# MoE expert jobs: new order of gate, up and down pieces, with the down projections taken two blocks at a time and a double-buffered hidden product

A Trainium2 kernel in raw Bass, reviewed for correctness before it was run.

## The reference

~~~python
import math
import jax, jax.numpy as jnp
from jax import lax
import numpy as np
D_MODEL = 1024
BATCH = 1
SEQ = 256
DEPTH = 2
D_MIX = D_MODEL
D_MLSTM = D_MIX // 2
D_SB = D_MIX - D_MLSTM
H_MLSTM = 4
DH_MLSTM = D_MLSTM // H_MLSTM
H_SB = 8
DH_SB = D_SB // H_SB
CONV_K = 4
MLSTM_CHUNK = 64
SB_BLOCK = 128
P_IN = 4 * D_MLSTM + 2 * H_MLSTM + 3 * D_SB
D_FF_DENSE = 2752
N_EXPERTS = 8
TOP_K = 2
D_FF_EXPERT = 3584
N_DENSE_LAYERS = (DEPTH + 1) // 2
N_MOE_LAYERS = DEPTH // 2
EPS = 1e-6
M_INIT = -1e30
kernel_name = 'hybrid_mlstm_stickbreak_moe'
def _rmsnorm(x, g):
    xf = x.astype(jnp.float32)
    y = xf * lax.rsqrt(jnp.mean(xf * xf, axis=-1, keepdims=True) + EPS)
    return (y * g.astype(jnp.float32)).astype(x.dtype)
def _headwise_rmsnorm(x, g, n_heads):
    B, S, D = x.shape
    xf = x.astype(jnp.float32).reshape(B, S, n_heads, D // n_heads)
    y = xf * lax.rsqrt(jnp.mean(xf * xf, axis=-1, keepdims=True) + EPS)
    return y.reshape(B, S, D) * g.astype(jnp.float32)
def _to_heads(x, n_heads):
    B, S, D = x.shape
    return x.reshape(B, S, n_heads, D // n_heads).transpose(0, 2, 1, 3)
def _from_heads(x):
    B, H, S, dh = x.shape
    return x.transpose(0, 2, 1, 3).reshape(B, S, H * dh)
def _split_columns(proj):
    widths = (D_MLSTM, D_MLSTM, D_MLSTM, D_MLSTM, H_MLSTM, H_MLSTM, D_SB, D_SB, D_SB)
    out = []
    off = 0
    for w in widths:
        out.append(proj[..., off:off + w])
        off += w
    return out
def _causal_conv_silu(x, w, b):
    S = x.shape[1]
    xp = jnp.pad(x, ((0, 0), (CONV_K - 1, 0), (0, 0)))
    y = b
    for tap in range(CONV_K):
        y = y + xp[:, tap:tap + S, :] * w[tap]
    return jax.nn.silu(y)
def _mlstm_chunkwise(q, k, v, i_pre, f_pre):
    B, H, S, DH = q.shape
    L = MLSTM_CHUNK
    NC = S // L
    q = q.astype(jnp.float32)
    k = k.astype(jnp.float32) * (DH ** -0.5)
    v = v.astype(jnp.float32)
    log_i = i_pre.astype(jnp.float32)
    log_f = jax.nn.log_sigmoid(f_pre.astype(jnp.float32))
    def to_chunks(a):
        return jnp.moveaxis(a.reshape(B, H, NC, L, *a.shape[3:]), 2, 0)
    qc, kc, vc = to_chunks(q), to_chunks(k), to_chunks(v)
    ic, fc = to_chunks(log_i), to_chunks(log_f)
    causal = jnp.tril(jnp.ones((L, L), dtype=bool))
    def step(carry, inp):
        C, n, m = carry
        q_, k_, v_, i_, lf = inp
        b = jnp.cumsum(lf, axis=-1)
        d = b[..., :, None] - b[..., None, :] + i_[..., None, :]
        d = jnp.where(causal, d, -jnp.inf)
        inter = b + m[..., None]
        m_t = jnp.maximum(inter, jnp.max(d, axis=-1))
        w = jnp.exp(d - m_t[..., None])
        s = jnp.einsum('bhtd,bhsd->bhts', q_, k_) * w
        a_inter = jnp.exp(inter - m_t)
        num = a_inter[..., None] * jnp.einsum('bhtd,bhde->bhte', q_, C) + jnp.einsum('bhts,bhse->bhte', s, v_)
        den = a_inter * jnp.einsum('bhtd,bhd->bht', q_, n) + jnp.sum(s, axis=-1)
        h = num / jnp.maximum(jnp.abs(den), jnp.exp(-m_t))[..., None]
        b_last = b[..., -1]
        g = b_last[..., None] - b + i_
        m_new = jnp.maximum(b_last + m, jnp.max(g, axis=-1))
        decay = jnp.exp(b_last + m - m_new)
        wk = jnp.exp(g - m_new[..., None])[..., None] * k_
        C_new = decay[..., None, None] * C + jnp.einsum('bhsd,bhse->bhde', wk, v_)
        n_new = decay[..., None] * n + jnp.sum(wk, axis=2)
        return (C_new, n_new, m_new), h
    init = (jnp.zeros((B, H, DH, DH), jnp.float32),
            jnp.zeros((B, H, DH), jnp.float32),
            jnp.full((B, H), M_INIT, jnp.float32))
    _, hc = lax.scan(step, init, (qc, kc, vc, ic, fc))
    return jnp.moveaxis(hc, 0, 2).reshape(B, H, S, DH)
def _stick_breaking_attention(q, k, v):
    B, H, S, DH = q.shape
    scale = DH ** -0.5
    outs = []
    for blk in range(S // SB_BLOCK):
        t0 = blk * SB_BLOCK
        t1 = t0 + SB_BLOCK
        q_blk = q[:, :, t0:t1].astype(jnp.float32)
        k_blk = k[:, :, :t1].astype(jnp.float32)
        v_blk = v[:, :, :t1].astype(jnp.float32)
        z = jnp.einsum('bhtd,bhsd->bhts', q_blk, k_blk) * scale
        t_idx = t0 + jnp.arange(SB_BLOCK)[:, None]
        s_idx = jnp.arange(t1)[None, :]
        strict = s_idx < t_idx
        log_beta = jax.nn.log_sigmoid(z)
        log_rest = jnp.where(strict, jax.nn.log_sigmoid(-z), 0.0)
        rev = lax.cumsum(log_rest, axis=3, reverse=True)
        after = jnp.pad(rev[..., 1:], ((0, 0), (0, 0), (0, 0), (0, 1)))
        a = jnp.exp(jnp.where(strict, log_beta + after, -jnp.inf))
        outs.append(jnp.einsum('bhts,bhse->bhte', a, v_blk))
    return jnp.concatenate(outs, axis=2)
def _hybrid_mixer(h, w_in, b_igate, b_fgate, conv_w, conv_b, g_mlstm, g_sb, w_out):
    proj = h @ w_in
    q_m, k_m, v_m, o_m, i_pre, f_pre, q_s, k_s, v_s = _split_columns(proj)
    qk = _causal_conv_silu(jnp.concatenate([q_m, k_m], axis=-1), conv_w, conv_b)
    q_m, k_m = qk[..., :D_MLSTM], qk[..., D_MLSTM:]
    i_h = (i_pre + b_igate).transpose(0, 2, 1)
    f_h = (f_pre + b_fgate).transpose(0, 2, 1)
    h_m = _mlstm_chunkwise(_to_heads(q_m, H_MLSTM), _to_heads(k_m, H_MLSTM),
                           _to_heads(v_m, H_MLSTM), i_h, f_h)
    h_m = jax.nn.sigmoid(o_m.astype(jnp.float32)) * _headwise_rmsnorm(_from_heads(h_m), g_mlstm, H_MLSTM)
    h_s = _stick_breaking_attention(_to_heads(q_s, H_SB), _to_heads(k_s, H_SB), _to_heads(v_s, H_SB))
    h_s = _headwise_rmsnorm(_from_heads(h_s), g_sb, H_SB)
    mixed = jnp.concatenate([h_m, h_s], axis=-1).astype(h.dtype)
    return (mixed @ w_out).astype(h.dtype)
def _swiglu(h, w_gate, w_up, w_down):
    return (jax.nn.silu(h @ w_gate) * (h @ w_up)) @ w_down
def _moe_swiglu(h, w_router, w_gate, w_up, w_down):
    logits = (h @ w_router).astype(jnp.float32)
    top_val, top_idx = lax.top_k(logits, TOP_K)
    top_w = jax.nn.softmax(top_val, axis=-1)
    combine = jnp.sum(jax.nn.one_hot(top_idx, N_EXPERTS, dtype=jnp.float32) * top_w[..., None], axis=-2)
    combine = combine.astype(h.dtype)
    out = jnp.zeros_like(h)
    for e in range(N_EXPERTS):
        out = out + combine[..., e:e + 1] * _swiglu(h, w_gate[e], w_up[e], w_down[e])
    return out
def setup_inputs(seed: int = 0) -> dict:
    key = jax.random.key(seed)
    ks = jax.random.split(key, 20)
    f32 = jnp.float32
    nrm = lambda k, shape, fan_in: jax.random.normal(k, shape, f32) * (fan_in ** -0.5)
    return {
        'x': jax.random.normal(ks[0], (BATCH, SEQ, D_MODEL), f32),
        'norm_mix_g': 1.0 + 0.02 * jax.random.normal(ks[1], (DEPTH, D_MODEL), f32),
        'w_in': nrm(ks[2], (DEPTH, D_MODEL, P_IN), D_MODEL),
        'b_igate': 0.1 * jax.random.normal(ks[3], (DEPTH, H_MLSTM), f32),
        'b_fgate': 3.0 + 3.0 * jax.random.uniform(ks[4], (DEPTH, H_MLSTM), f32),
        'conv_w': nrm(ks[5], (DEPTH, CONV_K, 2 * D_MLSTM), CONV_K),
        'conv_b': 0.02 * jax.random.normal(ks[6], (DEPTH, 2 * D_MLSTM), f32),
        'g_mlstm': 1.0 + 0.02 * jax.random.normal(ks[7], (DEPTH, D_MLSTM), f32),
        'g_sb': 1.0 + 0.02 * jax.random.normal(ks[8], (DEPTH, D_SB), f32),
        'w_out': nrm(ks[9], (DEPTH, D_MIX, D_MODEL), D_MIX),
        'norm_ffn_g': 1.0 + 0.02 * jax.random.normal(ks[10], (DEPTH, D_MODEL), f32),
        'ffn_w_gate': nrm(ks[11], (N_DENSE_LAYERS, D_MODEL, D_FF_DENSE), D_MODEL),
        'ffn_w_up': nrm(ks[12], (N_DENSE_LAYERS, D_MODEL, D_FF_DENSE), D_MODEL),
        'ffn_w_down': nrm(ks[13], (N_DENSE_LAYERS, D_FF_DENSE, D_MODEL), D_FF_DENSE),
        'w_router': nrm(ks[14], (N_MOE_LAYERS, D_MODEL, N_EXPERTS), D_MODEL),
        'moe_w_gate': nrm(ks[15], (N_MOE_LAYERS, N_EXPERTS, D_MODEL, D_FF_EXPERT), D_MODEL),
        'moe_w_up': nrm(ks[16], (N_MOE_LAYERS, N_EXPERTS, D_MODEL, D_FF_EXPERT), D_MODEL),
        'moe_w_down': nrm(ks[17], (N_MOE_LAYERS, N_EXPERTS, D_FF_EXPERT, D_MODEL), D_FF_EXPERT),
        'norm_final_g': 1.0 + 0.02 * jax.random.normal(ks[18], (D_MODEL,), f32),
    }
def reference(x, norm_mix_g, w_in, b_igate, b_fgate, conv_w, conv_b, g_mlstm, g_sb, w_out,
              norm_ffn_g, ffn_w_gate, ffn_w_up, ffn_w_down, w_router, moe_w_gate, moe_w_up,
              moe_w_down, norm_final_g):
    h = x
    for layer in range(DEPTH):
        y = _rmsnorm(h, norm_mix_g[layer])
        h = h + _hybrid_mixer(y, w_in[layer], b_igate[layer], b_fgate[layer], conv_w[layer],
                              conv_b[layer], g_mlstm[layer], g_sb[layer], w_out[layer])
        y = _rmsnorm(h, norm_ffn_g[layer])
        j = layer // 2
        if layer % 2 == 0:
            h = h + _swiglu(y, ffn_w_gate[j], ffn_w_up[j], ffn_w_down[j])
        else:
            h = h + _moe_swiglu(y, w_router[j], moe_w_gate[j], moe_w_up[j], moe_w_down[j])
    return _rmsnorm(h, norm_final_g)
_drawn_inputs = setup_inputs
def setup_inputs(seed=0):
    import zlib
    import numpy as np
    out = dict(_drawn_inputs(seed))
    spreads = {}
    factors = {'b_igate': 38.205,
     'conv_b': 3.439,
     'g_mlstm': 2.902,
     'norm_final_g': 8.381,
     'g_sb': 3.972,
     'norm_ffn_g': 3.289}
    for name, (base, spread) in spreads.items():
        noise = np.random.default_rng([zlib.crc32(name.encode()), seed]).standard_normal(out[name].shape)
        drawn = base * np.exp(spread * noise) if base else spread * noise
        out[name] = __import__('jax').numpy.asarray(drawn.astype(out[name].dtype))
    for name, factor in factors.items():
        out[name] = (out[name] * factor).astype(out[name].dtype)
    return out
~~~

## The kernel before

This version passed the check below.

Parts that the change does not touch are left out, as marked.

~~~python
from contextlib import ExitStack
import concourse.bass as bass
from concourse import mybir
F32 = mybir.dt.float32
F32R = mybir.dt.float32r
BF16 = mybir.dt.bfloat16
I32 = mybir.dt.int32
U32 = mybir.dt.uint32
ALU = mybir.AluOpType
ACT = mybir.ActivationFunctionType
AX = mybir.AxisListType
P = 128
TT = 2
D = 1024
KC = D // P
DEPTH = 2
HM, DHM = 4, 128
HS, DHS = 8, 64
CONV_K = 4
DM = HM * DHM
GATES = 4 * DM
SBC = GATES + 2 * HM
FG = HM * KC
F_DENSE = 2752
F_EXPERT = 3584
E = 8
FB = 512
NEG = -1e30
EPS = 1e-6
NRAW = 6
NSPLIT = 3
PIECE = 2048
QS, KS, VS, QM, KM, VM, OM = range(7)
BLOCKS = 7
FIRST_COLUMN = [SBC, SBC + 512, SBC + 1024, 0, DM, 2 * DM, 3 * DM]
OUT_PIECES = (2, 3, 0, 1)
MIX_PIECES = 2 * BLOCKS + 4
DENSE_FULL = F_DENSE // FB
TAIL = F_DENSE - DENSE_FULL * FB
FFN_PIECES = 6 * DENSE_FULL + 3
EB = F_EXPERT // FB
JOB_PIECES = 6 * EB
MIX_BASE = [0, MIX_PIECES + FFN_PIECES]
FFN_BASE = MIX_PIECES
MOE_BASE = 2 * MIX_PIECES + FFN_PIECES
SLOTS = 96
EXTRA = 5
HEAD_BANK = (4, 5, 0, 1)
GATHER_BANK = (2, 3, 4, 6)
BEFORE_X, BEFORE_CHOICES, BEFORE_SLOTS = 37, (4, 10), 4
WIDE = 64
ROUTE_ACT = 6
JOBS = E + EXTRA
def gate_piece(f, half):
    return half if f == 0 else 4 + 6 * (f - 1) + half
def down_piece(f, half, blocks):
    return 8 + 6 * f + half if f < blocks - 1 else 6 * blocks - 2 + half
class Loop:
    def __init__(self):
        self.reg, self.per = None, {}
    def at(self, kind, value):
        return value if self.reg is None else self.reg * self.per[kind] + value
DUMP = E * P
def trunk(nc, x, w_in, b_igate, b_fgate, conv_w, conv_b, g_mlstm, g_sb, w_out,
          norm_ffn_g, ffn_w_gate, ffn_w_up, ffn_w_down, w_router, moe_w_gate, moe_w_up,
          moe_w_down, norm_final_g, w_gates, gx_columns, conv_columns, out):
    max_rows = nc.dram_tensor("max_rows", (DEPTH, HM, TT * P), F32, kind="Internal").ap()
    x_by_slot = nc.dram_tensor("x_by_slot", (DUMP + 2 * TT * P, D), F32, kind="Internal").ap()
    o_by_slot = nc.dram_tensor("o_by_slot", ((E - 1) * P, D), F32, kind="Internal").ap()
    with ExitStack() as ctx:
        def sb(name, shape, dt=F32):
            return ctx.enter_context(nc.sbuf_tensor(name, shape, dt))
        def sem(name):
            return ctx.enter_context(nc.semaphore(name))
# ... lines 75 to 82 left out
        with nc.sbuf_tensor("shift", [P, HM, 384], F32) as shift:
# ... lines 84 to 88 left out
        with nc.sbuf_tensor("sticks", [P, 1664], F32R) as sticks:
# ... lines 90 to 141 left out
        ps = ctx.enter_context(nc.psum_tensor("ps", [P, 8, 512], F32))
# ... lines 143 to 151 left out
        unused = [v.rearrange("p (t d) -> p t d", t=TT) for v in
                  (scratch[:, 1536:1792], scratch[:, 1792:2048], more[:, 1152:1408], more[:, 1408:])]
        silu = scratch[:, 0:1024]
        prod = scratch[:, 1024:2048]
        slots = more[:, 0:TT * P].rearrange("p (a t) -> p a t", a=2)
        o_hi, o_lo = hid_hi[:, 0, 512:], hid_lo[:, 0, 512:]
        o_plain = silu[:, 512:]
        rows = [y[0:HM, r // 2, 256 * (r % 2):256 * (r % 2) + 256] for r in range(4)]
        rows += [om[0:HM, r // 2, 256 * (r % 2):256 * (r % 2) + 256] for r in range(4)]
        diag = more[:, 1152:1152 + TT * P].rearrange("p (t n) -> p t n", t=TT)
        xT_f = qkc
        def later_keys(part, a):
            step = 768 * part + 384 * a + 256 + P
            return bass.AP(no_keys.tensor, no_keys.offset, [no_keys.ap[0], (step, 2), (1, P)])
        def column_half(v, i, c):
            return v[:, i, :].rearrange("p (k n) -> p k n", k=2)[:, :, 512 * c:512 * c + 512]
        def token_scale(v):
            return rb[:].rearrange("p (o t) -> p o t", o=1).to_broadcast([P, v, TT * P])
        def turned(s, half, c):
            bank = (0 if (s, half) == (ROUTE_SEAM, 1) else 2) + c // 2
            return ps[:, bank, TT * P * (c % 2):TT * P * (c % 2 + 1)]
        def first_rows(k):
            return ps[:, GATHER_BANK[k // 2], P * (k % 2):P * (k % 2) + SLOTS]
        scaled_h = vs
        def slot_columns(v):
            return v.rearrange("p (c t) -> p c t", t=P)[:, :, 0:SLOTS]
        x_slots = qkc[:, 0:4, :].rearrange("p c t -> p (c t)")
        extra = om[:, 0, 0:48].rearrange("p (i e) -> p i e", e=E)
        where = om[:, 0, 64:64 + 8 * TT * E].rearrange("p (i t e) -> p i t e", t=TT, e=E)
        o_rows = vm[:].rearrange("p t h d -> p (t h d)")[:, 0:D].rearrange("p (b c) -> p b c", b=2)
        picked = [[v.rearrange("p c t -> p (c t)") for v in pair]
                  for pair in ((qsT[:], ksT[:]), (vs[:], om[:]))]
        arrived = [sem(f"arrived{i}") for i in range(NRAW)]
        hi_ready = sem("hi_ready")
        lo_ready = sem("lo_ready")
        piece_used = sem("piece_used")
        x_in = [sem("x_in0"), sem("x_in1")]
        small_in = sem("small_in")
# ... lines 190 to 313 left out
        Y_ROUTE, Y_FINAL = 8, 10
        MIX_SEAM, FFN_SEAM, ROUTE_SEAM = (0, 2), 1, 3
        PER_JOB = {"piece": JOB_PIECES, "block": EB, "job": 1, "tile": TT, "half": 2, "stored": 16,
                   "part": 2 * TT}
        @block.sync
        def _(sp):
            loop = Loop()
            def load(i, parts):
                if loop.reg is not None or i >= NRAW:
                    sp.wait_ge(lo_ready, loop.at("piece", i - NRAW + 1))
                for place, src in parts:
                    sp.dma_start(place, src).then_inc(arrived[i % NRAW], 16)
            def cols(i, w, half, c0, n=FB):
                v = raw[:, i % NRAW, :].rearrange("p (k n) -> p k n", k=4)
                rows_ = w[half * 512:(half + 1) * 512, bass.ds(c0, n)]
                load(i, [(v, rows_.rearrange("(k p) n -> p k n", p=P))])
            def two_rows(i, w, r0):
                v = raw[:, i % NRAW, :].rearrange("p (k n) -> p k n", k=2)
                load(i, [(v, w[bass.ds(r0, 256), :].rearrange("(k p) n -> p k n", p=P))])
# ... lines 333 to 373 left out
            with sp.Fori(0, DENSE_FULL - 1) as r:
                loop.reg, loop.per = r, {"piece": 6}
                for half in range(2):
                    cols(n + 4 + half, wg, half, (r + 1) * FB)
                for half in range(2):
                    cols(n + 6 + half, wu, half, (r + 1) * FB)
                for half in range(2):
                    two_rows(n + 8 + half, wd, r * FB + 256 * half)
            loop.reg = None
            n += 6 * DENSE_FULL - 2
# ... lines 384 to 390 left out
            for half in range(2):
                two_rows(n, wd, c0 - FB + 256 * half)
                n += 1
            v = raw[:, n % NRAW, :].rearrange("p (k n) -> p k n", k=2)
            rest = P // 2
            load(n, [(v[:, 0], wd[c0:c0 + P, :])]
                 + [(v[r:r + rest, 1], wd[F_DENSE - rest:, :]) for r in (0, rest)])
            mixer(1)
            def job(e, next_rows=False):
                n = MOE_BASE
                def expert(w):
                    return w[0, bass.ds(e, 1)].rearrange("e r c -> (e r) c")
                for f in range(EB):
                    for w, o in ((moe_w_gate, 0), (moe_w_up, 2)):
                        for half in range(2):
                            cols(n + gate_piece(f, half) + o, expert(w), half, f * FB)
                    if f:
                        for half in range(2):
                            two_rows(n + down_piece(f - 1, half, EB), expert(moe_w_down),
                                     (f - 1) * FB + 256 * half)
                    if f == 3 and next_rows:
                        sp.wait_ge(x_sent, 16 * 2 * TT)
                        sp.wait_ge(xg_ps, loop.at("half", 2))
                        sp.dma_start(x_slots, x_by_slot[bass.ds((e + 1) * P, P), :]
                                     ).then_inc(x_slots_in, 16)
                for half in range(2):
                    two_rows(n + down_piece(EB - 1, half, EB), expert(moe_w_down),
                             (EB - 1) * FB + 256 * half)
            with sp.Fori(0, E - 1) as j:
                loop.reg, loop.per = j, PER_JOB
                job(j, next_rows=True)
            loop.reg = E - 1
            job(E - 1)
            sp.wait_ge(table_ready, 1)
            jobs = sp.value_load(table_i[0:1, EXTRA:EXTRA + 1], min_val=E, max_val=JOBS)
            with sp.Fori(E, JOBS) as j:
                loop.reg = j
                with sp.If(j < jobs):
                    e = sp.value_load(table_i[0:1, bass.ds(j - E, 1)], min_val=0, max_val=E - 1)
# ... lines 430 to 440 left out
        def _(pool):
# ... lines 442 to 445 left out
            pool.memset(zero_b[:], 0.0).then_inc(zero_ready, 1)
            step(pool.memset(ident[:], 0.0))
            pool.memset(eps[:], EPS).then_inc(eps_ready, 1)
            pool.wait_ge(pool_step, 1)
# ... lines 450 to 608 left out
        CONSTS = 10
        SMALL = 16 * 5
        @block.scalar
        def _(act):
# ... lines 613 to 619 left out
            def split(i):
                act.wait_ge(arrived[i % NRAW], arrival(i, loop))
                if loop.reg is not None or i >= NSPLIT:
                    act.wait_ge(piece_used, loop.at("piece", i - NSPLIT + 1))
                act.activation(whi[:, i % NSPLIT, :], raw[:, i % NRAW, :], ACT.Copy
                               ).then_inc(hi_ready, 1)
            def split_columns(i):
                act.wait_ge(arrived[i % NRAW], arrival(i, loop))
                act.wait_ge(piece_used, loop.at("piece", i - NSPLIT + 1))
                for c in range(2):
                    act.activation(column_half(whi, i % NSPLIT, c), column_half(raw, i % NRAW, c),
# ... lines 631 to 657 left out
            def hT_copy(s, half, to, upto=KC):
                act.wait_ge(hT_ps, 4 * (s - 1) + 2 * half + TT)
                for c in range(min(4, upto - 4 * half)):
                    k = 4 * half + c
                    if s == FFN_SEAM and k == 2 * OUT_PIECES[3]:
                        act.wait_ge(piece_used, MIX_BASE[0] + MIX_PIECES)
                    act.activation(to[:, k, :], turned(s, half, c), ACT.Copy,
                                   scale=gT[:, s, k:k + 1]).then_inc(hT_hi_ready, 1)
# ... lines 666 to 683 left out
            def mixer(l):
# ... lines 685 to 731 left out
                def evacuate(b):
                    act.wait_ge(piece_used, n + 2 * b + 2)
                    bank = ps[:, 2 * (b % 2):2 * (b % 2) + 2, :]
                    if b == VM:
# ... lines 736 to 857 left out
            def gate_silu(f, last_piece, width=512):
                act.wait_ge(piece_used, last_piece)
                if f == 0:
                    act.wait_ge(rstd_ready, FFN_SEAM + 1)
# ... lines 862 to 912 left out
                                   ACT.Copy).then_inc(xg_hi_ready, 1)
            def scatter_matrix():
                act.wait_ge(scatT_ps, loop.at("job", 2 - E))
                act.activation(scatT[0:SLOTS], ps[0:SLOTS, 6, 0:256].rearrange("p (t c) -> p t c", t=TT),
                               ACT.Copy).then_inc(scatT_ready, 1)
            def e_silu(i, f):
                act.wait_ge(piece_used, loop.at("piece", n + i + 1))
                act.activation(silu[0:SLOTS, 0:512], ps[0:SLOTS, 2 * (f % 2), :], ACT.Silu
                               ).then_inc(e_sil, 1)
            def hid_high(f):
                act.wait_ge(e_hidT, loop.at("block", f + 1))
                if f >= 2:
                    act.wait_ge(piece_used, loop.at("piece", n + down_piece(f - 2, 1, EB) + 1))
                act.activation(hid_hi[:, f % 2, 0:512], ps[:, 4 + f % 2, :], ACT.Copy
                               ).then_inc(e_hid_hi, 1)
            def rest_of_job(then_next):
                for i in range(4, JOB_PIECES + (4 if then_next else 0)):
                    if i == JOB_PIECES - 4:
                        hid_high(EB - 1)
                    if then_next or i + NSPLIT < JOB_PIECES - 1:
                        split(n + i + NSPLIT)
                    elif i == JOB_PIECES - 4:
                        split_columns(n + JOB_PIECES - 1)
                        tables("sqrt_and_others")
                    for f in range(1, EB):
                        if i == gate_piece(f, 1):
                            hid_high(f - 1)
                            act.wait_ge(e_prod, loop.at("block", f))
                            e_silu(i, f)
                    if i == JOB_PIECES - 3 and then_next:
                        gathered(1)
                    if i == JOB_PIECES - 1 and then_next:
                        for c in range(2):
                            if c == 0:
                                act.wait_ge(o_sum, loop.at("job", 1))
                            else:
                                act.wait_ge(piece_used, loop.at("piece", n + JOB_PIECES))
                            act.activation(o_rows[:, c, :], ps[:, 6 + c, :], ACT.Copy
                                           ).then_inc((o_copied, o_free)[c], 1)
                        act.wait_ge(o_copied, loop.at("job", 1))
                        act.wait_ge(o_free, loop.at("job", 2))
                        act.dma_start(o_by_slot[bass.ds(loop.reg * P, P), :]
                                      .rearrange("p (b c) -> p b c", b=2), o_rows
                                      ).then_inc(o_stored, 16)
                    if i == JOB_PIECES + 3:
                        e_silu(i, 0)
                        act.wait_ge(o_stored, loop.at("stored", 16))
            def rows_of_job_behind():
                for c in range(2):
                    if c == 0:
                        act.wait_ge(o_sum, loop.at("job", 0))
                    else:
                        act.wait_ge(piece_used, loop.at("piece", n))
                    act.activation((o_hi, o_plain)[c][0:SLOTS], ps[0:SLOTS, 6 + c, :], ACT.Copy
                                   ).then_inc(o_hi_ready, 1)
# ... lines 968 to 1016 left out
        def _(dve):
# ... lines 1018 to 1029 left out
            def split(i):
                dve.wait_ge(hi_ready, loop.at("piece", i + 1))
                dve.tensor_tensor(wlo[:, i % NSPLIT, :], raw[:, i % NRAW, :],
                                  whi[:, i % NSPLIT, :].bitcast(F32), ALU.subtract).then_inc(lo_ready, 1)
# ... lines 1034 to 1085 left out
            def mixer(l):
# ... lines 1087 to 1129 left out
                def evacuate(b):
                    dve.wait_ge(piece_used, n + 2 * b + 2)
                    dve.wait_ge(rb_ready, l + 1)
                    bank = ps[:, 2 * (b % 2):2 * (b % 2) + 2, :].rearrange(
# ... lines 1134 to 1286 left out
            def add_row(used, s, m):
                if m < 3:
                    dve.wait_ge(sums_out, 3 * (s - 1) + m + 1)
                else:
                    dve.wait_ge(piece_used, used)
                c, t = m // TT, m % TT
                part = h[:, t, 512 * c:512 * c + 512]
# ... lines 1294 to 1301 left out
            def hidden(f):
                dve.wait_ge(piece_used, loop.at("piece", FFN_BASE + gate_piece(f, 1) + 3))
                for t in range(TT):
                    v = slice(512 * t, 512 * t + 512)
# ... lines 1306 to 1340 left out
            for i in range(3):
                split_upto(n + i + 3)
                if i == 1:
                    dve.wait_ge(piece_used, n + 2)
                    tail_hidden()
            for t in range(TT):
# ... lines 1347 to 1410 left out
            def gathered(o):
                for half in range(2):
                    dve.wait_ge(xg_hi_ready, loop.at("half", 2 * o + half - 1))
                    c = slice(4 * half, 4 * half + 4)
                    dve.tensor_tensor(xT_lo[:, c, 0:SLOTS], slot_columns(ps[:, 2 + half, :]),
                                      xT_hi[:, c, 0:SLOTS].bitcast(F32), ALU.subtract
                                      ).then_inc(xg_ready, 1)
            def hid_low(f):
                dve.wait_ge(e_hid_hi, loop.at("block", f + 1))
                dve.tensor_tensor(hid_lo[:, f % 2, 0:512], ps[:, 4 + f % 2, :],
                                  hid_hi[:, f % 2, 0:512].bitcast(F32), ALU.subtract
                                  ).then_inc(e_hid, 1)
            def e_product(f, o=0):
                dve.wait_ge(e_sil, loop.at("block", f + 1 + EB * o))
                dve.tensor_tensor(prod[0:SLOTS, 0:512], silu[0:SLOTS, 0:512], ps[0:SLOTS, 2 * (f % 2) + 1, :],
                                  ALU.mult).then_inc(e_prod, 1)
            def split_columns(i):
                dve.wait_ge(last_left_hi, loop.at("job", 2 - E))
                for c in range(2):
                    if c:
                        dve.wait_ge(hi_ready, loop.at("piece", i + 1))
                    dve.tensor_tensor(column_half(wlo, i % NSPLIT, c), column_half(raw, i % NRAW, c),
                                      column_half(whi, i % NSPLIT, c).bitcast(F32), ALU.subtract
                                      ).then_inc((last_left, lo_ready)[c], 1)
            def add_job_behind(last=False):
                dve.wait_ge(o_hi_ready, loop.at("half", 1))
                dve.tensor_tensor(o_lo[0:SLOTS], ps[0:SLOTS, 6, :], o_hi[0:SLOTS].bitcast(F32), ALU.subtract
# ... lines 1438 to 1467 left out
            def routed_rows(t):
                dve.wait_ge(gain_in[1], gains_in[5])
                dve.scalar_tensor_tensor(y[:, t, :], h[:, t, :], rstd[:, t:t + 1], gains[:, 1, :],
                                         ALU.mult, ALU.mult).then_inc(y_ready, 1)
            def add_picked(k):
                t, c = k // 2, k % 2
                dve.wait_ge(picked_in, 16 * 2 * TT)
                dve.wait_ge(pick_w_ready, 1)
                if c:
                    dve.wait_ge(picked_added, k)
                dve.scalar_tensor_tensor(h[:, t, :], picked[t][c], pick_w[:, t, c:c + 1], h[:, t, :],
                                         ALU.mult, ALU.add).then_inc(picked_added, 1)
            def rest_of_job(then_next, with_picks=False):
                for i in range(4, JOB_PIECES + (4 if then_next else 0)):
                    if i == JOB_PIECES - 4:
                        hid_low(EB - 1)
                    for f in range(1, EB):
                        if i == gate_piece(f, 1) + 2:
                            dve.wait_ge(piece_used, loop.at("piece", n + i + 1))
                            e_product(f)
                    if then_next or i + NSPLIT < JOB_PIECES - 1:
                        split(n + i + NSPLIT)
                    elif i == JOB_PIECES - 4:
                        split_columns(n + JOB_PIECES - 1)
                    for f in range(1, EB):
                        if i == gate_piece(f, 1):
                            hid_low(f - 1)
                    if i == JOB_PIECES - 3 and then_next:
                        gathered(1)
                    if with_picks and i in (15, 21, 27, 33):
                        add_picked((i - 15) // 6)
                    if i == JOB_PIECES + 3:
                        e_product(0, 1)
            def start_of_job(first=False):
                if not first:
                    gathered(0)
                    for i in range(4):
                        split(n + i + NSPLIT)
                else:
                    for k in range(KC):
                        if k % 2 == 0:
                            dve.wait_ge(xg_first_hi, k + 2)
                        ins = dve.scalar_tensor_tensor(
# ... lines 1511 to 1526 left out
            with dve.Fori(0, E - 1) as j:
                loop.reg, loop.per = j, PER_JOB
                rest_of_job(then_next=True)
            loop.reg = E - 1
            rest_of_job(then_next=False, with_picks=True)
# ... lines 1532 to 1547 left out
        def _(pe):
            loop = Loop()
            def passes(acc, x_hi, x_lo, w_hi, w_lo, start, stop, weights_move):
# ... lines 1551 to 1554 left out
                return ins
            def piece(i, k):
                pe.wait_ge(lo_ready, loop.at("piece", i + 1))
                return (whi[:, i % NSPLIT, :].rearrange("p (k n) -> p k n", k=k),
                        wlo[:, i % NSPLIT, :].rearrange("p (k n) -> p k n", k=k))
# ... lines 1560 to 1586 left out
            def first_piece_out(i):
                hi, lo = (v[:, i, :].rearrange("p (k n) -> p k n", k=4) for v in (whi, wlo))
                for k in range(4):
                    kk = 4 * i + k
                    for m, (w, x) in enumerate(((hi, xT_hi), (hi, xT_lo), (lo, xT_hi))):
# ... lines 1592 to 1595 left out
                        for c in range(4):
# ... lines 1597 to 1600 left out
                            ins = pe.matmul(ps[:, c // 2, 256 * (c % 2):256 * (c % 2) + 256],
                                            w[:, k, c * P:(c + 1) * P], x[:, kk, :],
                                            start=kk == 0 and m == 0 and c % 2 == 0,
                                            stop=kk == KC - 1 and m == 2, skip_group_check=True)
                ins.then_inc(piece_used, 1)
            def first_columns_out(i, half, s):
                pe.wait_ge(lo_ready, i + 1)
                hi, lo = (v[:, i % NSPLIT, :].rearrange("p (k n) -> p k n", k=4) for v in (whi, wlo))
                for two in range(2):
# ... lines 1610 to 1618 left out
                    if half == 0 and two == 0:
                        for t in range(TT):
                            transpose_h(s, 1, t)
                ins.then_inc(piece_used, 1)
            def second_columns_out(i, bank):
                hi, lo = (v[:, i % NSPLIT, :].rearrange("p (k n) -> p k n", k=4) for v in (whi, wlo))
                for two in range(2):
                    pe.wait_ge((part_lo[2], lo_ready)[two], (1, i + 1)[two])
                    for c in range(4):
                        acc = ps[:, bank + c // 2, 256 * (c % 2):256 * (c % 2) + 256]
                        for k in (2 * two, 2 * two + 1):
                            ins = passes(acc, xT_hi[:, k, :], xT_lo[:, k, :],
                                         hi[:, k, c * P:(c + 1) * P], lo[:, k, c * P:(c + 1) * P],
                                         start=k == 0 and c % 2 == 0, stop=False, weights_move=False)
                ins.then_inc(piece_used, 1)
            def token_scales(s):
                if s == 0:
# ... lines 1636 to 1666 left out
            def columns_out(i, half, bank, between=None):
                hi, lo = piece(i, 4)
                for c in range(4):
# ... lines 1670 to 1676 left out
                    if c == 1 and between is not None:
                        pair_sums(*between)
                ins.then_inc(piece_used, 1)
            def tokens_out(i, half, bank, between=None):
                hi, lo = piece(i, 4)
                for t in range(TT):
# ... lines 1683 to 1688 left out
                    if t == 0 and between is not None:
                        pair_sums(*between)
                ins.then_inc(piece_used, 1)
            def two_rows_out(i, hi_of, lo_of, first, last, chunks=(0, 1), tiles=(0, 1), seam=None):
                hi, lo = piece(i, 2)
# ... lines 1694 to 1706 left out
                if 1 in chunks and 1 in tiles:
                    ins.then_inc(piece_used, 1)
            def mixer(l):
                n, q, s = MIX_BASE[l], 2 * l, MIX_SEAM[l]
# ... lines 1711 to 1850 left out
            def first_tokens_out(i, half, s):
                hi, lo = piece(i, 4)
                for two in range(2):
# ... lines 1854 to 1861 left out
                    if half == 0 and two == 0:
                        for t in range(TT):
                            transpose_h(s, 1, t)
                ins.then_inc(piece_used, 1)
            def hid_transposes(f, chunks=4):
                for t in range(TT):
# ... lines 1868 to 1908 left out
            for half in range(2):
# ... lines 1910 to 1912 left out
                for t in range(TT):
                    ts = slice(t * P, (t + 1) * P)
                    for k in range(4):
                        kk = 4 * half + k
                        ins = passes(ps[:, t, 0:2 * TAIL], xT_hi[:, kk, ts], xT_lo[:, kk, ts],
                                     hi[:, k, :], lo[:, k, :], start=half == 0 and k == 0,
                                     stop=half == 1 and k == 3, weights_move=True)
                ins.then_inc(piece_used, 1)
                n += 1
            down(n, DENSE_FULL - 1, lambda: hid_transposes(DENSE_FULL, 2))
# ... lines 1923 to 1928 left out
            for m in range(4):
# ... lines 1930 to 1938 left out
                if m in (1, 2):
                    transpose_h(MIX_SEAM[1], 0, m - 1)
            ins.then_inc(piece_used, 1)
            mixer(1)
            s = ROUTE_SEAM
# ... lines 1944 to 1980 left out
            def first_gather():
                for t in range(TT):
                    pe.wait_ge(slots_ready, t + 1)
                    for c in range(KC):
                        ins = pe.matmul(first_rows(c), h[:, t, c * P:(c + 1) * P], slots[:, t, 0:SLOTS],
                                        start=t == 0 and c % 2 == 0, stop=t == 1, skip_group_check=True)
                        if t == 1 and c % 2 == 1:
                            ins.then_inc(xg_ps if c % 4 == 3 else xg_first, 1)
            def gather(o):
                if o:
                    pe.wait_ge(x_slots_in, loop.at("stored", 16))
                else:
                    pe.wait_ge(slots_ready, loop.at("tile", 6 - 2 * E))
                for c in range(KC):
                    if o:
                        ins = pe.transpose(ps[:, 2 + c // 4, P * (c % 4):P * (c % 4) + SLOTS],
                                           x_slots[0:SLOTS, c * P:(c + 1) * P],
                                           ident[0:SLOTS, 0:SLOTS])
                    for t in range(TT if o == 0 else 0):
                        ins = pe.matmul(ps[:, 2 + c // 4, P * (c % 4):P * (c % 4) + SLOTS],
# ... lines 2001 to 2004 left out
            def scatter_matrix():
                for t in range(TT):
                    ins = pe.transpose(ps[0:SLOTS, 6, t * P:(t + 1) * P], slots[:, t, 0:SLOTS], ident[:])
                ins.then_inc(scatT_ps, 1)
            def product(i, bank, gathering=None, first=False):
                for half in range(2):
                    if gathering is not None and not first:
                        pe.wait_ge(xg_ready, loop.at("half", 2 * gathering + half + 1))
                    hi, lo = piece(n + i + half, 4)
                    for k in range(4):
                        kk = 4 * half + k
                        if first and k < 3:
                            pe.wait_ge(xg_first_lo, 3 * half + k + 1)
                        elif first:
                            pe.wait_ge(xg_ready, half + 1)
                        ins = passes(ps[:, bank, :], xT_hi[:, kk, 0:P], xT_lo[:, kk, 0:P],
                                     hi[:, k, :], lo[:, k, :], start=half == 0 and k == 0,
                                     stop=half == 1 and k == 3, weights_move=True)
                    ins.then_inc(piece_used, 1)
            def hid_transpose(f):
                pe.wait_ge(e_prod, loop.at("block", f + 1))
                if f >= 2:
                    pe.wait_ge(e_hid, loop.at("block", f - 1))
                for k in range(4):
                    ins = pe.transpose(ps[:, 4 + f % 2, k * P:k * P + SLOTS],
                                       prod[0:SLOTS, k * P:(k + 1) * P], ident[0:SLOTS, 0:SLOTS])
                ins.then_inc(e_hidT, 1)
            def down_piece_job(f, half):
                hi, lo = piece(n + down_piece(f, half, EB), 2)
                last = f == EB - 1 and half == 1
                order = [(kk, c) for kk in range(2) for c in range(2)]
                if last:
                    order = [(kk, c) for c in range(2) for kk in range(2)]
                for kk, c in order:
                    hs = slice((2 * half + kk) * P, (2 * half + kk + 1) * P)
                    s = slice(c * 512, (c + 1) * 512)
                    ins = passes(ps[:, 6 + c, :], hid_hi[:, f % 2, hs], hid_lo[:, f % 2, hs],
                                 hi[:, kk, s], lo[:, kk, s],
                                 start=f == 0 and half == 0 and kk == 0,
                                 stop=last and kk == 1, weights_move=True)
                    if last and (kk, c) == (1, 0):
                        ins.then_inc(o_sum, 1)
                ins.then_inc(piece_used, 1)
            def down_job(f):
                pe.wait_ge(e_hid, loop.at("block", f + 1))
                down_piece_job(f, 0)
                if f == EB - 2:
                    hid_transpose(EB - 1)
                down_piece_job(f, 1)
            def scatter_left():
                pe.wait_ge(o_ready, loop.at("job", 2 - E))
                for t in range(TT):
                    bank = ps[:, 2 + 2 * t, :]
                    pe.matmul(bank, scatT[0:SLOTS, t, :], o_hi[0:SLOTS], start=True, stop=False,
                              skip_group_check=True)
                    pe.matmul(bank, scatT[0:SLOTS, t, :], o_lo[0:SLOTS], start=False, stop=True,
                              skip_group_check=True).then_inc(scat_ps, 1)
            def scatter_right():
                pe.wait_ge(o_hi_ready, loop.at("half", 4))
                for t in range(TT):
                    pe.matmul(ps[:, 3 + 2 * t, :], scatT[0:SLOTS, t, :].bitcast(F32), o_plain[0:SLOTS],
                              start=True, stop=True, skip_group_check=True).then_inc(scat_ps, 1)
            def last_down():
                f = EB - 1
                i = n + down_piece(f, 0, EB)
                pe.wait_ge(e_hid, loop.at("block", f + 1))
                for c in range(2):
                    for half in range(2):
                        if (c, half) == (0, 1):
                            pe.wait_ge(last_left, loop.at("job", 2 - E))
                        else:
                            pe.wait_ge(lo_ready, loop.at("piece", i + half + 1))
                        hi, lo = (column_half(v, (i + half) % NSPLIT, c) for v in (whi, wlo))
                        for kk in range(2):
                            hs = slice((2 * half + kk) * P, (2 * half + kk + 1) * P)
                            ins = passes(ps[:, 6 + c, :], hid_hi[:, f % 2, hs], hid_lo[:, f % 2, hs],
                                         hi[:, kk, :], lo[:, kk, :], start=False,
                                         stop=half == 1 and kk == 1, weights_move=True)
                        if c:
                            ins.then_inc(piece_used, 1)
                    if c == 0:
                        ins.then_inc(o_sum, 1)
            def start_of_job(first=False):
                if first:
                    first_gather()
                else:
                    gather(0)
                    scatter_matrix()
                product(0, 0, gathering=0, first=first)
                product(2, 1)
            def rest_of_job(then_next):
                for f in range(1, EB):
                    if f >= 2:
                        pe.wait_ge(e_prod, loop.at("block", f - 1))
                    product(gate_piece(f, 0), 2 * (f % 2))
                    hid_transpose(f - 1)
                    product(gate_piece(f, 0) + 2, 2 * (f % 2) + 1)
                    if f == 1 and then_next:
                        pe.wait_ge(o_free, loop.at("job", 1))
                    elif f == 1:
                        pe.wait_ge(scatT_ready, loop.at("job", 2 - E))
                    down_job(f - 1)
                if then_next:
                    gather(1)
                    down_job(EB - 1)
                    product(JOB_PIECES, 0, gathering=1)
                    product(JOB_PIECES + 2, 1)
                else:
                    last_down()
                    scatter_left()
                    scatter_right()
            start_of_job(first=True)
            with pe.Fori(0, E - 1) as j:
                loop.reg, loop.per = j, PER_JOB
                rest_of_job(then_next=True)
            loop.reg = E - 1
            pe.wait_ge(slots_ready, 2 * TT)
            pe.wait_ge(o_free, E)
            scatter_matrix()
            rest_of_job(then_next=False)
            pe.wait_ge(table_ready, 1)
            jobs = pe.value_load(table_i[0:1, EXTRA:EXTRA + 1], min_val=E, max_val=JOBS)
            with pe.Fori(E, JOBS) as j:
                with pe.If(j < jobs):
                    loop.reg = j
                    pe.wait_ge(job_done, loop.at("job", 1))
                    start_of_job()
                    rest_of_job(then_next=False)
def arrival(i, loop):
    last = FFN_BASE + FFN_PIECES - 1
    more = 16 * sum(i >= d and (i - d) % NRAW == 0 for d in (last - 4, last - 3, last, last))
    n = 16 * (i // NRAW + 1) + more
    return n if loop.reg is None else loop.reg * (16 * (loop.per["piece"] // NRAW)) + n
_INS = ['x', 'w_in', 'b_igate', 'b_fgate', 'conv_w', 'conv_b', 'g_mlstm', 'g_sb',
        'w_out', 'norm_ffn_g', 'ffn_w_gate', 'ffn_w_up', 'ffn_w_down', 'w_router', 'moe_w_gate',
        'moe_w_up', 'moe_w_down', 'norm_final_g']
def kernel(**inputs):
# ... lines 2142 to 2146 left out
    for name in _INS:
        a = np.ascontiguousarray(inputs[name])
        arrays[f"in_{name}_dram"] = a
        args.append(nc.dram_tensor(f"in_{name}_dram", a.shape, mybir.dt.from_np(a.dtype),
# ... lines 2151 to 2153 left out
    args.append(nc.dram_tensor("w_gates_dram", (P, DEPTH * 2 * FG), F32, kind="ExternalInput").ap())
# ... lines 2155 to 2159 left out
    args.append(nc.dram_tensor("gx_columns_dram", gx.shape, F32, kind="ExternalInput").ap())
# ... lines 2161 to 2163 left out
    args.append(nc.dram_tensor("conv_columns_dram", (P, KC * DEPTH * (CONV_K + 1)), F32,
                               kind="ExternalInput").ap())
    args.append(nc.dram_tensor("out_dram", (1, TT * P, D), F32, kind="ExternalOutput").ap())
# ... lines 2167 to 2170 left out
~~~

## The change

Within each expert job the seven 512-wide hidden blocks are regrouped. After block 0, gate and up run for two blocks, and then the two pending down projections run back to back. `block_gate` and `block_down` give the new piece numbers to all engines. `prod` becomes two halves through `block_rows(f)`, so two products can wait for their transposes. The hidden transposes, the hi/lo splits, the last transpose, the gather of the next job's rows and the pick additions move to matching places.

~~~diff
--- before.py
+++ after.py
@@ -54,8 +54,12 @@
 def gate_piece(f, half):
     return half if f == 0 else 4 + 6 * (f - 1) + half
 def down_piece(f, half, blocks):
     return 8 + 6 * f + half if f < blocks - 1 else 6 * blocks - 2 + half
+def block_gate(f, half):
+    return half if f == 0 else 2 * (6 * ((f - 1) // 2) + 2 + 2 * ((f - 1) % 2)) + half
+def block_down(f, half):
+    return 2 * (6 * (f // 2) + 6 + f % 2) + half if f < EB - 1 else JOB_PIECES - 2 + half
 class Loop:
     def __init__(self):
         self.reg, self.per = None, {}
     def at(self, kind, value):
@@ -172,8 +176,10 @@
             return ps[:, bank, TT * P * (c % 2):TT * P * (c % 2 + 1)]
         def first_rows(k):
             return ps[:, GATHER_BANK[k // 2], P * (k % 2):P * (k % 2) + SLOTS]
         scaled_h = vs
+        def block_rows(f):
+            return prod[0:SLOTS, 512 * (f % 2):512 * (f % 2) + 512]
         def slot_columns(v):
             return v.rearrange("p (c t) -> p c t", t=P)[:, :, 0:SLOTS]
         x_slots = qkc[:, 0:4, :].rearrange("p c t -> p (c t)")
         extra = om[:, 0, 0:48].rearrange("p (i e) -> p i e", e=E)
@@ -402,20 +408,19 @@
                     return w[0, bass.ds(e, 1)].rearrange("e r c -> (e r) c")
                 for f in range(EB):
                     for w, o in ((moe_w_gate, 0), (moe_w_up, 2)):
                         for half in range(2):
-                            cols(n + gate_piece(f, half) + o, expert(w), half, f * FB)
-                    if f:
-                        for half in range(2):
-                            two_rows(n + down_piece(f - 1, half, EB), expert(moe_w_down),
-                                     (f - 1) * FB + 256 * half)
-                    if f == 3 and next_rows:
+                            cols(n + block_gate(f, half) + o, expert(w), half, f * FB)
+                    for d in (f - 2, f - 1):
+                        for half in range(2 if f in (2, 4, 6) else 0):
+                            two_rows(n + block_down(d, half), expert(moe_w_down), d * FB + 256 * half)
+                    if f == 4 and next_rows:
                         sp.wait_ge(x_sent, 16 * 2 * TT)
                         sp.wait_ge(xg_ps, loop.at("half", 2))
                         sp.dma_start(x_slots, x_by_slot[bass.ds((e + 1) * P, P), :]
                                      ).then_inc(x_slots_in, 16)
                 for half in range(2):
-                    two_rows(n + down_piece(EB - 1, half, EB), expert(moe_w_down),
+                    two_rows(n + block_down(EB - 1, half), expert(moe_w_down),
                              (EB - 1) * FB + 256 * half)
             with sp.Fori(0, E - 1) as j:
                 loop.reg, loop.per = j, PER_JOB
                 job(j, next_rows=True)
@@ -921,9 +926,9 @@
                                ).then_inc(e_sil, 1)
             def hid_high(f):
                 act.wait_ge(e_hidT, loop.at("block", f + 1))
                 if f >= 2:
-                    act.wait_ge(piece_used, loop.at("piece", n + down_piece(f - 2, 1, EB) + 1))
+                    act.wait_ge(piece_used, loop.at("piece", n + block_down(f - 2, 1) + 1))
                 act.activation(hid_hi[:, f % 2, 0:512], ps[:, 4 + f % 2, :], ACT.Copy
                                ).then_inc(e_hid_hi, 1)
             def rest_of_job(then_next):
                 for i in range(4, JOB_PIECES + (4 if then_next else 0)):
@@ -934,10 +939,12 @@
                     elif i == JOB_PIECES - 4:
                         split_columns(n + JOB_PIECES - 1)
                         tables("sqrt_and_others")
                     for f in range(1, EB):
-                        if i == gate_piece(f, 1):
-                            hid_high(f - 1)
+                        if i == block_gate(f, 1):
+                            if f % 2 == 0:
+                                hid_high(f - 2)
+                                hid_high(f - 1)
                             act.wait_ge(e_prod, loop.at("block", f))
                             e_silu(i, f)
                     if i == JOB_PIECES - 3 and then_next:
                         gathered(1)
@@ -1421,9 +1428,9 @@
                                   hid_hi[:, f % 2, 0:512].bitcast(F32), ALU.subtract
                                   ).then_inc(e_hid, 1)
             def e_product(f, o=0):
                 dve.wait_ge(e_sil, loop.at("block", f + 1 + EB * o))
-                dve.tensor_tensor(prod[0:SLOTS, 0:512], silu[0:SLOTS, 0:512], ps[0:SLOTS, 2 * (f % 2) + 1, :],
+                dve.tensor_tensor(block_rows(f), silu[0:SLOTS, 0:512], ps[0:SLOTS, 2 * (f % 2) + 1, :],
                                   ALU.mult).then_inc(e_prod, 1)
             def split_columns(i):
                 dve.wait_ge(last_left_hi, loop.at("job", 2 - E))
                 for c in range(2):
@@ -1481,22 +1488,23 @@
                 for i in range(4, JOB_PIECES + (4 if then_next else 0)):
                     if i == JOB_PIECES - 4:
                         hid_low(EB - 1)
                     for f in range(1, EB):
-                        if i == gate_piece(f, 1) + 2:
+                        if i == block_gate(f, 1) + 2:
                             dve.wait_ge(piece_used, loop.at("piece", n + i + 1))
                             e_product(f)
                     if then_next or i + NSPLIT < JOB_PIECES - 1:
                         split(n + i + NSPLIT)
                     elif i == JOB_PIECES - 4:
                         split_columns(n + JOB_PIECES - 1)
                     for f in range(1, EB):
-                        if i == gate_piece(f, 1):
+                        if i == block_gate(f, 1) and f % 2 == 0:
+                            hid_low(f - 2)
                             hid_low(f - 1)
                     if i == JOB_PIECES - 3 and then_next:
                         gathered(1)
-                    if with_picks and i in (15, 21, 27, 33):
-                        add_picked((i - 15) // 6)
+                    if with_picks and i in (15, 18, 25, 30):
+                        add_picked((15, 18, 25, 30).index(i))
                     if i == JOB_PIECES + 3:
                         e_product(0, 1)
             def start_of_job(first=False):
                 if not first:
@@ -2026,12 +2034,12 @@
                 if f >= 2:
                     pe.wait_ge(e_hid, loop.at("block", f - 1))
                 for k in range(4):
                     ins = pe.transpose(ps[:, 4 + f % 2, k * P:k * P + SLOTS],
-                                       prod[0:SLOTS, k * P:(k + 1) * P], ident[0:SLOTS, 0:SLOTS])
+                                       block_rows(f)[:, k * P:(k + 1) * P], ident[0:SLOTS, 0:SLOTS])
                 ins.then_inc(e_hidT, 1)
             def down_piece_job(f, half):
-                hi, lo = piece(n + down_piece(f, half, EB), 2)
+                hi, lo = piece(n + block_down(f, half), 2)
                 last = f == EB - 1 and half == 1
                 order = [(kk, c) for kk in range(2) for c in range(2)]
                 if last:
                     order = [(kk, c) for c in range(2) for kk in range(2)]
@@ -2047,10 +2055,8 @@
                 ins.then_inc(piece_used, 1)
             def down_job(f):
                 pe.wait_ge(e_hid, loop.at("block", f + 1))
                 down_piece_job(f, 0)
-                if f == EB - 2:
-                    hid_transpose(EB - 1)
                 down_piece_job(f, 1)
             def scatter_left():
                 pe.wait_ge(o_ready, loop.at("job", 2 - E))
                 for t in range(TT):
@@ -2065,9 +2071,9 @@
                     pe.matmul(ps[:, 3 + 2 * t, :], scatT[0:SLOTS, t, :].bitcast(F32), o_plain[0:SLOTS],
                               start=True, stop=True, skip_group_check=True).then_inc(scat_ps, 1)
             def last_down():
                 f = EB - 1
-                i = n + down_piece(f, 0, EB)
+                i = n + block_down(f, 0)
                 pe.wait_ge(e_hid, loop.at("block", f + 1))
                 for c in range(2):
                     for half in range(2):
                         if (c, half) == (0, 1):
@@ -2095,18 +2101,24 @@
             def rest_of_job(then_next):
                 for f in range(1, EB):
                     if f >= 2:
                         pe.wait_ge(e_prod, loop.at("block", f - 1))
-                    product(gate_piece(f, 0), 2 * (f % 2))
-                    hid_transpose(f - 1)
-                    product(gate_piece(f, 0) + 2, 2 * (f % 2) + 1)
+                    product(block_gate(f, 0), 2 * (f % 2))
+                    if f % 2 == 0:
+                        hid_transpose(f - 2)
+                        hid_transpose(f - 1)
+                    product(block_gate(f, 0) + 2, 2 * (f % 2) + 1)
                     if f == 1 and then_next:
                         pe.wait_ge(o_free, loop.at("job", 1))
                     elif f == 1:
                         pe.wait_ge(scatT_ready, loop.at("job", 2 - E))
-                    down_job(f - 1)
-                if then_next:
-                    gather(1)
+                    if f % 2 == 0:
+                        down_job(f - 2)
+                        if f == EB - 1:
+                            hid_transpose(EB - 1)
+                        if f == EB - 1 and then_next:
+                            gather(1)
+                        down_job(f - 1)
                     down_job(EB - 1)
                     product(JOB_PIECES, 0, gathering=1)
                     product(JOB_PIECES + 2, 1)
                 else:
~~~

## The check

The check is the build for the chip, then a run in the instruction-level simulator with its race detector on. The run must end, and the outputs must be finite and agree with the reference within bounds. The ways it can end:

A. it passes
B. a data race: two accesses to the same memory (SBUF, PSUM or DRAM) that nothing orders, a PSUM bank conflict among them
C. a semaphore race: a wait that different increments can meet, or an increment or clear that is not ordered with a wait and can change what the wait sees
D. deadlock or hang: instructions wait on each other for ever, whether the build finds the cycle, the simulator stops, or the run times out
E. NaN or inf turns up in an output or on the way
F. wrong values: finite, but they differ from the reference by more than the check allows
G. a read of memory that was never written or still holds another tile's data, or an access out of bounds
H. the build refuses the kernel: no space, an operand or instruction that the hardware rules do not allow, or a check of the builder such as low-precision accumulation
I. the chip stops the program with an error

## The review, before the run

**Piece numbering.** EB = 7 and JOB_PIECES = 42.
- `block_gate` gives 0, 4, 8, 16, 20, 28, 32, with up at +2.
- `block_down` gives 12, 14, 24, 26, 36, 38, 40.
- Together they cover 0 to 41 once each. SP's loop, with downs at f = 2, 4, 6 and block 6 at the end, issues them in that order. Safe.

**`prod` halves.** `e_product(2)` at DVE i = 11 rewrites half 0. DVE ran `hid_low(0)` at i = 9, behind `e_hid_hi` and `e_hidT`, so the transpose has read it. Half 1 covers scratch columns 1536 to 2047, which also carry `unused` views. Their users are not shown, but they appear to belong to the mixer, long before.

**`hid_hi` and banks 4/5.** `hid_high(f)` waits for `block_down(f - 2, 1) + 1`, and `hid_transpose(f)` waits for `e_hid` f-1. Both match the new order. `hid_transpose(6)` stands between down 4 and down 5, and ACT's `hid_high(6)` at i = 38 needs that transpose and down 4. `gather(1)` writes banks 2/3 after f = 6 has waited for `e_prod` 6. Safe as intended.

**PE `rest_of_job`, the place that deserves the least trust.** The hunk removes `if then_next:` together with `gather(1)`. Only the gather returns, as `if f == EB - 1 and then_next:` inside the loop. The context lines `down_job(EB - 1)`, `product(JOB_PIECES, 0, gathering=1)` and `product(JOB_PIECES + 2, 1)` keep their indentation, which is that of the `for f` body.

The following `else:` now aligns with `for f in range(1, EB):`. Python accepts this as a for-else. The hunk counts (18 old lines, 24 new) agree that no replacement `if` exists. So the last down projection and the next job's first products are emitted for every f from 1 to 6. `last_down()` and both scatters are emitted for every call, because the loop has no `break`.

**Trace of job 0, f = 1.**
- PE runs gate pieces 4, 5 and up pieces 6, 7, which brings `piece_used` to n+8. It passes `o_free` as before, and f is odd, so no transpose and no pending down is issued.
- PE then enters `down_job(6)`: `pe.wait_ge(e_hid, loop.at("block", f + 1))` asks for 7.
- `e_hid` is 0. It rises only in DVE's `hid_low`, behind ACT's `hid_high`, behind `e_hidT` from PE's own `hid_transpose`. The first of those comes at f = 2, behind this wait.

The other engines cannot help:
- ACT at i = 8 calls `split(n+11)`, which needs `piece_used` n+9, and blocks.
- DVE waits for `hi_ready` n+12 with 11 past n delivered.
- SP can load through n+16. Piece n+17 needs `lo_ready` n+12, so SP blocks as well.

The cycle is closed on the first trip. Even with another starting count, `down_job(6)` would wait for pieces 40 and 41 before pieces 8 to 39 had been consumed.

**Other outcomes that could come first.**
- In the then-next loop the stray `last_down` and `scatter_left` build waits of `loop.at("job", 2 - E)`, which is j - 6 and negative for j < 6. A range check at build could object, but nothing shown makes one.
- `down_piece_job(6)` starts with `start=False` on banks 6/7. Other callers of `passes` already open half-bank groups without a start, so a group check at build is unlikely, and the wait precedes these matmuls at run time.
- Before the hang only `e_product(1)` touches new bytes, and it is ordered behind `piece_used` and `e_sil`.
- No output values are reached, so numerics do not enter.

Chances: A 1%, B 3%, C 2%, D 87%, E 0%, F 1%, G 1%, H 5%, I 0%.

Forecast: D.

## The result

The version deadlocked.

~~~text
DeadlockException: Deadlock detected!
simulate(): machine quiescent with 7 timeline(s) still parked — deadlock:
  core 0 I-10746: parked on SemWait { wait: SyncWait { sync_type: semaphore, id: 107, ant_name: Some("lo_ready"), wait_mode: sem_ge_reg, wait_value: None, wait_reg: Some("SP_tmp_322") }, receive_overhead_ns: 0 }
  core 0 I-1377: parked on SemWait { wait: SyncWait { sync_type: semaphore, id: 222, ant_name: Some("o_stored"), wait_mode: sem_ge_imm, wait_value: Some(112), wait_reg: None }, receive_overhead_ns: 8 }
  core 0 I-2108: parked on SemWait { wait: SyncWait { sync_type: semaphore, id: 108, ant_name: Some("piece_used"), wait_mode: sem_ge_reg, wait_value: None, wait_reg: Some("Activation_tmp_2105") }, receive_overhead_ns: 8 }
  core 0 I-2111: parked on DeviceAcquire { device: Engine { engine: Activation, component: WAIT_STAGE }, role: OTHER, parts: DeviceParts { mask: 65535, mode: 0 } }
  core 0 I-3703: parked on SemWait { wait: SyncWait { sync_type: semaphore, id: 106, ant_name: Some("hi_ready"), wait_mode: sem_ge_reg, wait_value: None, wait_reg: Some("DVE_tmp_3700") }, receive_overhead_ns: 7 }
  core 0 I-3705: parked on DeviceAcquire { device: Engine { engine: DVE, component: WAIT_STAGE }, role: OTHER, parts: DeviceParts { mask: 65535, mode: 0 } }
  core 0 I-7304: parked on SemWait { wait: SyncWait { sync_type: semaphore, id: 234, ant_name: Some("e_hid"), wait_mode: sem_ge_reg, wait_value: None, wait_reg: Some("PE_tmp_7300") }, receive_overhead_ns: 12 }
  Core 0: PE waits for DVE, DVE waits for ACT, ACT waits for PE.
  The program has branches, so an instruction said to be still to come may never run.
  Core 0: PE is stuck at I-7304 (RegisterAlu, just before kernel.py:1561): e_hid (Sem234) is 0 and must be >= 7. DVE I-3711 (TensorTensor, kernel.py:1427) would add 1, but comes 4 instructions after I-3703, where DVE is stuck; 20 more instructions would add to it.
  Core 0: DVE is stuck at I-3703 (TensorTensor, kernel.py:1039): hi_ready (Sem106) is 80 and must be >= 81. ACT I-2079 (Activation, kernel.py:629) adds 1 on each pass of its loop, and ACT is stuck in that loop at I-2108; 118 more instructions would add to it.
  Core 0: ACT is stuck at I-2108 (Activation, kernel.py:629): piece_used (Sem108) is 77 and must be >= 78. PE I-7249 (Matmult, kernel.py:1561) adds 1 on each pass of its loop, and PE is stuck in that loop at I-7304; 225 more instructions would add to it.
[cut]
~~~

## The repair

A later version passed the same check. Against the failing version:

~~~diff
--- before.py
+++ after.py
@@ -2112,18 +2112,19 @@
                     elif f == 1:
                         pe.wait_ge(scatT_ready, loop.at("job", 2 - E))
                     if f % 2 == 0:
                         down_job(f - 2)
                         if f == EB - 1:
                             hid_transpose(EB - 1)
                         if f == EB - 1 and then_next:
                             gather(1)
                         down_job(f - 1)
+                if then_next:
                     down_job(EB - 1)
                     product(JOB_PIECES, 0, gathering=1)
                     product(JOB_PIECES + 2, 1)
                 else:
                     last_down()
                     scatter_left()
                     scatter_right()
             start_of_job(first=True)
             with pe.Fori(0, E - 1) as j:
~~~

## Why

**The fault.** The hunk in PE's `rest_of_job` deletes `if then_next:` together with `gather(1)`. It brings back only the gather, inside the `for f` loop. The three lines below it, starting with `down_job(EB - 1)`, keep their indentation. With the `if` gone, that is the indentation of the loop body. The later `else:` now aligns with `for f in range(1, EB):`, so Python reads it as a for-else and raises no error. The last down projection and the next job's two products are therefore emitted for every f from 1 to 6.

**The counts.** `MIX_PIECES` is 18 and `FFN_PIECES` is 33, so n = `MOE_BASE` = 69. `start_of_job` uses pieces n to n+3, and f = 1 uses n+4 to n+7. `piece_used` stops at 77, the value in the message.

PE then reaches `down_job(6)`, whose `pe.wait_ge(e_hid, loop.at("block", f + 1))` asks for 7j + 7. The message asks for 7, so this is the first trip, j = 0.

**Code order.**
- On PE, the f = 1 body holds the `down_job(EB - 1)` wait. The first `hid_transpose` of the job comes later, in the f = 2 body.
- On ACT, `split(n+11)` at i = 8 comes before `hid_high(0)` at i = 9.
- On DVE, `split(n+11)` at i = 8 comes before `hid_low(0)` at i = 9.

**Who waits for whom.**
- PE waits for `e_hid` ≥ 7, which only DVE's `hid_low` raises.
- DVE waits for `hi_ready` ≥ 81, that is piece 80 = n+11, which ACT must split.
- ACT waits for `piece_used` ≥ 78, because piece 80 reuses the slot of piece 77. PE's next increment of `piece_used` stands behind its `e_hid` wait.

Freeing ACT and DVE would not help. `hid_low` needs `e_hid_hi`, `hid_high` needs `e_hidT`, and only PE's later `hid_transpose` raises `e_hidT`. That is why `e_hid` is still 0.

**Victims.** SP, parked on `lo_ready`, follows from DVE's stop. The wait for `o_stored` ≥ 112 needs 16 from each of the 7 trips of the expert loop, and the first trip never ends.

**The repair.** It adds the single line `if then_next:`, indented with the `for`. That puts `down_job(EB - 1)` and the two products after the loop and only when `then_next` is true. It also pairs the `else:` with the `if` again. `hid_transpose(0)` to `hid_transpose(6)` are then issued before `down_job(6)`, so `e_hid` can reach 7. This cures the order of work and does not merely quiet the check, since no wait was relaxed.

`block_gate`, `block_down`, `block_rows`, the paired `hid_high` and `hid_low` calls, the moved transpose, the moved gather and the new pick positions are all unchanged in the version that passed. They have nothing to do with the fault.

**Not settled.** The stray later work was never reached, so what it would have done is not run. That includes the for-else `last_down()` inside the expert loop. The register value of SP's wait and the engine that owns I-1377 are not shown.

## On a chip

A chip would hang too, because PE waits for a semaphore value that only work behind PE's own wait can produce. This rests on the code's order and on the Trainium skill's "Debugging Trainium Hangs", which names an unsatisfiable set of semaphore waits as a usual cause of a kernel hang. A chip run is not run.

## The review in hindsight

The review was right in both letter and cause. The deciding step was reading the indentation of the context lines below the deleted `if`: "The following `else:` now aligns with `for f in range(1, EB):`. Python accepts this as a for-else." It confirmed from the hunk counts that no replacement `if` existed. It then traced the f = 1 pass in numbers.

Those numbers match the message. `piece_used` at n+8 is 77, ACT's need of n+9 is 78, DVE's need of n+12 is 81, and PE needs `e_hid` 7 while it is 0. It also saw that SP would stop on `lo_ready`.

Its hedge on H, over waits with a negative count, did not come about: the build went through and the simulator ran until the stall. The safe findings on piece numbers, `prod` halves, `hid_hi` and the gather agree with the repaired version, which keeps those lines and passed.

## What to carry to other kernels

When a change moves lines out of an `if` in a Python kernel builder, check which block the untouched lines below now belong to, and which statement a following `else` pairs with. A for-else is legal Python and draws no error. When work has been reordered, trace the first pass of the loop and ask for each wait whether its producer needs anything that the same engine issues only later.
